# A change to a kernel

A Trainium2 kernel in Tile. Each change is traced through the code before it is run; then its result is given, and at the end why.

## The inputs

From the reference program:

~~~python
D_MODEL = 2048
BATCH = 1
SEQ = 512
DEPTH = 1
DEC_BATCH = 8
DEC_SEQ = 4
PAST_LEN = 4096
PAGE_SIZE = 128
D_MIX = D_MODEL
W_A = D_MIX // 2
W_B = D_MIX - W_A
HGRN_EXPAND = 128
H_A = W_A // HGRN_EXPAND
DK = HGRN_EXPAND
DV = W_A // H_A
CONV_W = 3
N_META = 16
CHUNK = 64
EPS = 1e-6
F_FLOOR = 1e-30
SPLITS = (W_A, W_A, W_A, W_A, W_B, W_B, W_B, W_B)
D_IN = sum(SPLITS)
kernel_name = "hymba_hgrn2_shortconv_decode_step"
_drawn_inputs = setup_inputs
def setup_inputs(seed: int = 0) -> dict:
    key = jax.random.key(seed)
    ks = jax.random.split(key, 12)
    f32 = jnp.float32
    return {
        "x_prompt": jax.random.normal(ks[0], (BATCH, SEQ, D_MODEL), f32),
        "x_sample": jax.random.normal(ks[1], (DEC_BATCH, DEC_SEQ, D_MODEL), f32),
        "state_hgrn": 0.5 * jax.random.normal(ks[2], (DEPTH, DEC_BATCH, H_A, DK, DV), f32),
        "state_conv": jax.random.normal(ks[3], (DEPTH, DEC_BATCH, CONV_W - 1, W_B), f32),
        "meta_tokens": jax.random.normal(ks[4], (N_META, D_MODEL), f32),
        "w_in": jax.random.normal(ks[5], (DEPTH, D_MODEL, D_IN), f32) * D_MODEL ** -0.5,
        "conv_w": jax.random.normal(ks[6], (DEPTH, CONV_W, W_B), f32) * CONV_W ** -0.5,
        "lb_param": 0.5 * jax.random.normal(ks[7], (DEPTH, H_A * DK), f32),
        "hgrn_norm_w": 1.0 + 0.02 * jax.random.normal(ks[8], (DEPTH, DV), f32),
        "w_out": jax.random.normal(ks[9], (DEPTH, D_MIX, D_MODEL), f32) * D_MIX ** -0.5,
        "pre_norm_w": 1.0 + 0.02 * jax.random.normal(ks[10], (DEPTH, D_MODEL), f32),
        "post_norm_w": 1.0 + 0.02 * jax.random.normal(ks[11], (DEPTH, D_MODEL), f32),
    }
def setup_inputs(seed=0):
    import zlib
    import numpy as np
    out = dict(_drawn_inputs(seed))
    spreads = {}
    factors = {}
    for name, (base, spread) in spreads.items():
        noise = np.random.default_rng([zlib.crc32(name.encode()), seed]).standard_normal(out[name].shape)
        drawn = base * np.exp(spread * noise) if base else spread * noise
        out[name] = __import__('jax').numpy.asarray(drawn.astype(out[name].dtype))
    for name, factor in factors.items():
        out[name] = (out[name] * factor).astype(out[name].dtype)
    return out
~~~

## The kernel

This version passes the check below.

~~~python
from contextlib import ExitStack
import concourse.bass as bass
import concourse.tile as tile
from concourse import mybir
from concourse.masks import make_identity
from concourse._compat import with_exitstack
F32 = mybir.dt.float32
F32R = mybir.dt.float32r
I32 = mybir.dt.int32
U8 = mybir.dt.uint8
AF = mybir.ActivationFunctionType
ALU = mybir.AluOpType
PSUM = bass.MemoryType.PSUM
P = 128
D = 2048
KT = D // P
SEQ = 512
NM = 16
NB = 8
TS = 4
NS = NB * TS
H = 8
LS = NM
L0 = NM + NS
TOK = NM + NS + SEQ
NOUT = NS + SEQ
HALF = L0 + SEQ // 2
W = SEQ // 2
MS = SEQ
EPS = 1e-6
FLOOR = 1e-30
KC = 8
LEVELS = (1, 2, 4, 8, 16, 32, 64)
KI = (0, 2, 1, 3)
QI = (2, 0, 3, 1)
EARLY = 7
class _InOrder:
    def __init__(self, tc, eng):
        self.tc, self.eng = tc, eng
    def __getattr__(self, name):
        op = getattr(self.eng, name)
        return lambda *a, **k: self.tc.keep_in_program_order(op(*a, **k))
@with_exitstack
def hymba_kernel(
    ctx: ExitStack,
    tc: tile.TileContext,
    x_prompt, x_sample, state_hgrn, state_conv, meta_tokens, w_in, conv_w, lb_param,
    hgrn_norm_w, w_out, pre_norm_w, post_norm_w, masks, bmask,
    y_prompt, y_sample, ns_hgrn_p, ns_conv_p, ns_hgrn_s, ns_conv_s,
):
    nc = tc.nc
    V, A, G, T = (_InOrder(tc, e) for e in (nc.vector, nc.scalar, nc.gpsimd, nc.tensor))
    const = ctx.enter_context(tc.tile_pool(name="const", bufs=1))
    wpool = ctx.enter_context(tc.tile_pool(name="wpool", bufs=1))
    mixp = ctx.enter_context(tc.tile_pool(name="mixp", bufs=1))
    ps_mm = ctx.enter_context(tc.tile_pool(name="ps_mm", bufs=3, space=PSUM))
    ps_lv = ctx.enter_context(tc.tile_pool(name="ps_lv", bufs=2, space=PSUM))
    ps_o = ctx.enter_context(tc.tile_pool(name="ps_o", bufs=1, space=PSUM))
    ps_tr = ctx.enter_context(tc.tile_pool(name="ps_tr", bufs=2, space=PSUM))
    xin = ExitStack()
    xpool = xin.enter_context(tc.tile_pool(name="xpool", bufs=1, side="right"))
    xh = xpool.tile([P, KT, TOK], F32R, name="xh")
    xl = xpool.tile([P, KT, TOK], F32R, name="xl")
    mixf = mixp.tile([P, KT, NOUT], F32, name="mixf")
    flat = mixf.rearrange("p e t -> p (e t)")
    pre = ExitStack()
    xr = pre.enter_context(tc.tile_pool(name="xr", bufs=1))
    XT = [(0, 96), (96, 200), (200, HALF), (HALF, HALF + P), (HALF + P, TOK)]
    xraw = [xr.tile([b - a, D], F32, name=f"xraw{i}") for i, (a, b) in enumerate(XT)]
    def load_x(i):
        a, b = XT[i]
        if i == 0:
            nc.sync.dma_start(xraw[0][L0:b], x_prompt[0, 0:b - L0])
            nc.sync.dma_start(wpr, pre_norm_w[0].rearrange("(r c) -> r c", c=P))
            nc.sync.dma_start(xraw[0][0:NM], meta_tokens)
            nc.sync.dma_start(xraw[0][LS:L0], x_sample.rearrange("b t d -> (b t) d"))
        else:
            nc.sync.dma_start(xraw[i], x_prompt[0, a - L0:b - L0])
    wts = {}
    raws = {}
    w2d = w_in[0]
    cols = [g * 1024 + i * P for i in range(H) for g in (1, 0, 2, 3, 5, 6, 4, 7)]
    nld = npr = 0
    def load_to(n):
        nonlocal nld
        while nld < min(n, len(cols) + KT):
            i = nld
            nld += 1
            src, c0 = (w2d, cols[i]) if i < len(cols) else (w_out[0], (i - len(cols)) * P)
            raws[i] = []
            for kc in range(KT // KC):
                raw = wpool.tile([P, KC, P], F32, name=f"raw_{i}_{kc}", tag="raw", bufs=4)
                nc.sync.dma_start(
                    raw,
                    src[kc * KC * P:(kc + 1) * KC * P, c0:c0 + P].rearrange("(k p) e -> p k e", p=P),
                )
                raws[i].append(raw)
    def prep_chunk(i, kc, sub):
        raw = raws[i][kc]
        wh = wpool.tile([P, KC, P], F32R, name=f"wh_{i}_{kc}", tag="wh", bufs=4)
        wl = wpool.tile([P, KC, P], F32R, name=f"wl_{i}_{kc}", tag="wl", bufs=4)
        A.copy(wh, raw)
        sub.tensor_tensor(wl, raw, wh.bitcast(F32), op=ALU.subtract)
        wts.setdefault(i, []).append((wh, wl))
    def prep_to(n):
        nonlocal npr
        load_to(n)
        while npr < min(n, len(cols) + KT):
            for kc in range(KT // KC):
                prep_chunk(npr, kc, V)
            raws.pop(npr)
            npr += 1
    ident = const.tile([P, P], F32, name="ident")
    make_identity(nc, ident)
    epst = const.tile([P, 1], F32, name="epst")
    V.memset(epst, EPS)
    mask = const.tile([P, 8, W], U8, name="mask")
    bm = const.tile([3 * NS, NB], F32, name="bm")
    cst = const.tile([P, 8, 18], F32, name="cst")
    lbp = xr.tile([8, P], F32, name="lbp")
    wpr = xr.tile([16, P], F32, name="wpr")
    rest = const.tile([32, P], F32, name="rest")
    V.memset(rest, 0.0)
    load_x(0)
    load_x(1)
    load_x(2)
    load_to(1)
    load_to(2)
    load_x(3)
    load_x(4)
    nc.sync.dma_start(lbp, lb_param[0].rearrange("(r c) -> r c", c=P))
    nc.sync.dma_start(rest[0:24], conv_w[0].rearrange("j (r c) -> (j r) c", c=P))
    nc.sync.dma_start(rest[24:25], hgrn_norm_w)
    scr = flat[0:NB * 2, 3 * D:3 * D + 1024]
    nc.sync.dma_start(scr, state_conv[0].rearrange("b j c -> (b j) c"))
    maskf = flat[:, 2 * D:2 * D + 1024].rearrange("p (l c) -> p l c", c=P)
    nc.sync.dma_start(maskf, masks)
    nc.sync.dma_start(bm, bmask)
    par = const.tile([P, P], F32, name="par")
    wpre = par[:, 0:16]
    lb = par[:, 32:40]
    oml = par[:, 40:48]
    hnw = par[:, 88:89]
    A.activation(par[:, 127:128], epst, AF.Sqrt)
    warm = ps_mm.tile([P, SEQ], F32, name="warm", tag="mm")
    for _ in range(8):
        T.matmul(warm[:, 0:P], ident, ident, start=True, stop=True)
    pt = ps_o.tile([P, SEQ], F32, name="pt_pre", tag="o")
    def cw(j, c):
        return par[:, 64 + j * 8 + c:64 + j * 8 + c + 1]
    def rsq(s, ss, n, p, scale):
        z = const.tile([P, 4], F32, name="rsq_z", tag="rsq_z", bufs=3)[:p, 0:n]
        u = const.tile([P, 4], F32, name="rsq_u", tag="rsq_u", bufs=3)[:p, 0:n]
        A.activation(s, ss, AF.Sqrt, bias=epst[0:p], scale=scale)
        V.tensor_scalar(z, ss, -0.5 * scale, -0.5 * EPS, op0=ALU.mult, op1=ALU.add)
        V.reciprocal(s, s)
        V.tensor_tensor(u, s, s, op=ALU.mult)
        V.tensor_tensor(u, u, z, op=ALU.mult)
        V.scalar_tensor_tensor(s, u, 1.5, s, op0=ALU.add, op1=ALU.mult)
    ssp = const.tile([P, 2, 5], F32, name="ssp")
    rst = const.tile([P, 5], F32, name="rst")
    ones = xpool.tile([P, P], F32, name="ones")
    rB = xpool.tile([P, TOK], F32, name="rB")
    r2B = xpool.tile([P, TOK], F32, name="r2B")
    V.memset(ones, 1.0)
    V.memset(ssp, 1.0)
    junk, junk2 = flat[:, 0:D // 2], flat[:, D:D + D // 2]
    def norm_x(i):
        n = XT[i][1] - XT[i][0]
        x = xraw[i]
        A.activation(junk[:n], x[:, 0:D // 2], AF.Square, accum_out=ssp[:n, 0, i:i + 1])
        V.scalar_tensor_tensor(junk2[:n], x[:, D // 2:D], 1.0, x[:, D // 2:D], op0=ALU.mult,
                               op1=ALU.mult, accum_out=ssp[:n, 1, i:i + 1])
    def scales(tiles):
        c0, c1 = XT[tiles[0]][0], XT[tiles[-1]][1]
        n = max(XT[i][1] - XT[i][0] for i in tiles)
        sl = slice(tiles[0], tiles[-1] + 1)
        ss, r = ssp[:n, 0, sl], rst[:n, sl]
        V.tensor_tensor(ss, ss, ssp[:n, 1, sl], op=ALU.add)
        rsq(r, ss, len(tiles), n, 1.0 / D)
        dgs = []
        for i in tiles:
            n = XT[i][1] - XT[i][0]
            dg = xr.tile([n, n], F32, name=f"dg{i}")
            V.tensor_scalar(dg, ident[0:n, 0:n], rst[:n, i:i + 1], None, op0=ALU.mult)
            dgs.append(dg)
        pr = ps_o.tile([P, SEQ], F32, name=f"pr{tiles[0]}", tag="o")
        def spread_():
            for i, dg in zip(tiles, dgs):
                a, b = XT[i]
                T.matmul(pr[:, a - c0:b - c0], ones[0:b - a], dg, start=True, stop=True)
            A.activation(rB[:, c0:c1], pr[:, 0:c1 - c0], AF.Copy)
            A.activation(r2B[:, c0:c1], pr[:, 0:c1 - c0], AF.Square)
        return spread_
    def turn_x(tiles, k):
        c0, c1 = XT[tiles[0]][0], XT[tiles[-1]][1]
        pool, tag = ((ps_tr, "tr"), (ps_lv, "lv"))[k % 2]
        pt = pool.tile([P, SEQ], F32, name=f"xt{tiles[0]}_{k}", tag=tag)[:, 0:c1 - c0]
        for i in tiles:
            a, b = XT[i]
            T.transpose(pt[:, a - c0:b - c0], xraw[i][:, k * P:(k + 1) * P], ident[0:b - a, 0:b - a])
        A.activation(xh[:, k, c0:c1], pt, AF.Identity, scale=wpre[:, k:k + 1])
        V.scalar_tensor_tensor(xl[:, k, c0:c1], pt, wpre[:, k:k + 1], xh[:, k, c0:c1].bitcast(F32),
                               op0=ALU.mult, op1=ALU.subtract)
    side = {"gen": None, "every": 0, "n": 0}
    def start(gen, every):
        side.update(gen=gen, every=every, n=0)
    def tick():
        side["n"] += 1
        if side["gen"] is not None and side["n"] % side["every"] == 0:
            if next(side["gen"], 0) == 0:
                side["gen"] = None
    def mmtile(n, lo, hf):
        c0, c1 = ((lo, HALF), (HALF, TOK))[hf]
        return ps_mm.tile([P, SEQ], F32, name=f"mm{n}_{hf}", tag="mm")[:, 0:c1 - c0], c0, c1
    def mmk(n, out, k):
        o, c0, c1 = out
        wh, wl = (t[:, k % KC, :] for t in wts[n][k // KC])
        T.matmul(o, wh, xh[:, k, c0:c1], start=(k == 0), stop=False)
        T.matmul(o, wh, xl[:, k, c0:c1], start=False, stop=False)
        T.matmul(o, wl, xh[:, k, c0:c1], start=False, stop=(k == KT - 1))
    def projh(n, lo, hf):
        out = mmtile(n, lo, hf)
        for k in range(KT):
            mmk(n, out, k)
            tick()
        if hf:
            wts.pop(n)
        return out[0]
    def pieces(hf, o, lo, q_order=False):
        e, od = (W, 0) if q_order else (0, W)
        base = HALF if hf else lo
        def part(c, n, off, rev):
            return o[:, c - base:c - base + n], rB[:, c:c + n], off, rev
        if hf == 0:
            return part(lo, L0 - lo, MS, 0), part(L0, P, e, 0), part(L0 + P, P, od, 1)
        return part(HALF, P, e + P, 0), part(HALF + P, P, od + P, 1)
    def dst(t, off, n, rev):
        r = t[:, off:off + n]
        return r[:, ::-1] if rev else r
    T.transpose(pt[:, 0:16], wpr, ident[0:16, 0:16])
    V.tensor_copy(wpre, pt[:, 0:16])
    norm_x(0)
    for k in range(KT):
        turn_x((0, 1), k)
        if k == 10:
            prep_chunk(0, 0, G)
        if k == 14:
            prep_chunk(0, 1, G)
    f0 = mmtile(0, 0, 0)
    for k in range(4):
        turn_x((2,), k)
    for k in range(KT):
        mmk(0, f0, k)
        if k + 4 < KT:
            turn_x((2,), k + 4)
    prep_chunk(1, 0, V)
    norm_x(1)
    prep_chunk(1, 1, G)
    norm_x(2)
    npr = 2
    q0 = mmtile(1, LS, 0)
    for k in range(8):
        mmk(1, q0, k)
    spread_ = scales((0, 1, 2))
    for k in range(8, KT):
        if k == 9:
            spread_()
        if k >= 10:
            turn_x((3, 4), k - 10)
        mmk(1, q0, k)
    f1 = mmtile(0, 0, 1)
    for k in range(KT):
        mmk(0, f1, k)
        if k + 6 < KT:
            turn_x((3, 4), k + 6)
    norm_x(3)
    norm_x(4)
    scales((3, 4))()
    V, A, G, T = nc.vector, nc.scalar, nc.gpsimd, nc.tensor
    T.transpose(pt[:, 32:40], lbp, ident[0:8, 0:8])
    V.tensor_copy(lb, pt[:, 32:40])
    lbm = const.tile([P, 8], F32, name="lbm")
    lbe = const.tile([P, 8], F32, name="lbe")
    V.tensor_tensor(lbm, lb, lb, op=ALU.max)
    V.tensor_tensor(lbm, lb, lbm, op=ALU.subtract)
    A.activation(lbe, lbm, AF.Sigmoid)
    A.activation(lbm, lbm, AF.Sigmoid, scale=-1.0)
    V.reciprocal(lbm, lbm)
    V.tensor_tensor(lbe, lbe, lbm, op=ALU.mult)
    V.reciprocal(lbm, lbe)
    V.tensor_tensor(lbe, lbe, lbm, op=ALU.mult)
    V.tensor_tensor(lb, lbe, lbe, op=ALU.subtract)
    V.tensor_scalar(oml, lb, -1.0, 1.0, op0=ALU.mult, op1=ALU.add)
    V.tensor_copy(mask[:, :, 0:P], maskf)
    V.tensor_copy(mask[:, :, P:W], maskf)
    cbuf = const.tile([P, 8, 16], F32, name="cbuf")
    def small_rest():
        pt = ps_o.tile([P, SEQ], F32, name="pt_rest", tag="o")
        T.transpose(pt[:, 0:32], rest, ident[0:32, 0:32])
        V.tensor_copy(par[:, 64:96], pt[:, 0:32])
        for c in range(8):
            T.transpose(pt[:, 128 + c * 16:144 + c * 16], scr[:, c * P:(c + 1) * P], ident[0:16, 0:16])
        V.tensor_copy(cbuf.rearrange("p c r -> p (c r)"), pt[:, 128:256])
    first = {(0, 0): f0[0], (1, 0): q0[0], (0, 1): f1[0]}
    pre.close()
    convp = xin.enter_context(tc.tile_pool(name="convp", bufs=1, side="right"))
    att = ExitStack()
    work = att.enter_context(tc.tile_pool(name="work", bufs=1))
    a_t = work.tile([P, 2 * W + P], F32, name="a_t")
    as_t = work.tile([NS, NS], F32, name="as_t")
    q_m = work.tile([P, NB * 36], F32, name="q_m")
    ssq = work.tile([P, 5], F32, name="ssq")
    for t in (a_t, as_t, q_m):
        G.memset(t, 0.0)
    G.memset(ssq, 1.0)
    def tl(name, n, bufs=1, p=P, dt=F32, pool=None):
        return (pool or work).tile([p, n], dt, name=name, tag=name, bufs=bufs)
    def pairs(t, m):
        return (t[:, 0:2 * (m + W)].rearrange("p (two s) -> p two s", two=2)[:, :, 0:W]
                .rearrange("p two (n q) -> p n two q", q=2 * m)[:, :, :, 0:m])
    def halves(t, m):
        return t.rearrange("p (n two m) -> p n two m", two=2, m=m)
    def spread(t, n, m):
        return t.rearrange("p two (n o) -> p n two o", o=1).to_broadcast([P, n, 2, m])
    def head(h, n0):
        f = tl("f", 640)
        kb = tl("kb", 640)
        prep_to(n0 + 2)
        for hf in range(2):
            o = first[n0, hf] if (n0, hf) in first else projh(n0, 0, hf)
            for src, r, off, rev in pieces(hf, o, 0):
                V.tensor_tensor(dst(f, off, src.shape[-1], rev), src, r, op=ALU.mult)
        fu, ku = f[:, 0:TOK], kb[:, 0:TOK]
        A.activation(ku, fu, AF.Sigmoid, scale=-1.0)
        A.activation(fu, fu, AF.Sigmoid)
        V.tensor_scalar(fu, fu, oml[:, h:h + 1], lb[:, h:h + 1], op0=ALU.mult, op1=ALU.add)
        V.tensor_scalar(fu, fu, FLOOR, None, op0=ALU.max)
        V.tensor_scalar(ku, ku, oml[:, h:h + 1], None, op0=ALU.mult)
        prep_to(n0 + 3)
        q = tl("q", 640)
        for hf in range(2):
            o = first[n0 + 1, hf] if (n0 + 1, hf) in first else projh(n0 + 1, LS, hf)
            for src, r, off, rev in pieces(hf, o, LS, True):
                V.tensor_tensor(dst(q, off, src.shape[-1], rev), src, r, op=ALU.mult)
        prep_to(n0 + 4)
        if h == 0:
            small_rest()
        vt = tl("vt", 624)
        for hf in range(2):
            o = projh(n0 + 2, 0, hf)
            for src, r, off, rev in pieces(hf, o, 0):
                V.tensor_tensor(dst(vt, off, src.shape[-1], rev), src, r, op=ALU.mult)
        A.copy(
            vt[:, MS + L0:624].rearrange("p (r t) -> p r t", r=2),
            vt[:, MS + NM:MS + L0].rearrange("p (o t) -> p o t", o=1).to_broadcast([P, 2, NS]),
        )
        g = tl("g", NOUT)
        start(attend(h, f, kb, q, vt, g), 6 if h == H - 1 else 8)
        prep_to(n0 + 5)
        for hf in range(2):
            o = projh(n0 + 3, LS, hf)
            c = slice(0, HALF - LS) if hf == 0 else slice(HALF - LS, NOUT)
            zs = tl("zs", HALF - LS, bufs=2, pool=convp)[:, 0:o.shape[-1]]
            V.tensor_tensor(g[:, c], o, rB[:, c.start + LS:c.stop + LS], op=ALU.mult)
            A.activation(zs, g[:, c], AF.Sigmoid)
            V.tensor_tensor(g[:, c], g[:, c], zs, op=ALU.mult)
    def attend(h, f, kb, q, vt, g):
        s0 = work.tile([P, NB, P], F32, name="s0", tag="s0", bufs=1)
        nc.gpsimd.dma_start(s0, state_hgrn[0, :, h].rearrange("b k v -> k b v"))
        vps = ps_tr.tile([P, SEQ], F32, name="vps", tag="tr")
        for j in range(4):
            T.transpose(vps[:, j * P:(j + 1) * P], vt[:, j * P:(j + 1) * P], ident)
        v = tl("v", SEQ)
        A.copy(v, vps)
        yield
        vps2 = ps_tr.tile([P, SEQ], F32, name="vps2", tag="tr")
        T.transpose(vps2[0:NM, 0:P], vt[:, MS:MS + NM], ident)
        T.transpose(vps2[0:3 * NS, P:2 * P], vt[:, MS + NM:624], ident)
        vm = tl("vm", P, p=NM)
        vs = tl("vs", P, p=NS)
        vh = tl("vh", P, p=3 * NS, dt=F32R)
        A.copy(vm, vps2[0:NM, 0:P])
        A.copy(vs, vps2[0:NS, P:2 * P])
        A.copy(vh, vps2[0:3 * NS, P:2 * P])
        V.tensor_tensor(vh[NS:2 * NS], vps2[NS:2 * NS, P:2 * P], vh[NS:2 * NS].bitcast(F32),
                        op=ALU.subtract)
        vbd = tl("vbd", NB * P, p=3 * NS, dt=F32R)
        V.tensor_tensor(
            vbd.rearrange("p (b v) -> p b v", b=NB),
            vh.bitcast(F32).rearrange("p (o v) -> p o v", o=1).to_broadcast([3 * NS, NB, P]),
            bm.rearrange("p (b o) -> p b o", o=1).to_broadcast([3 * NS, NB, P]), op=ALU.mult,
        )
        def level_s(li, m):
            pss = ps_tr.tile([P, SEQ], F32, name="lvs", tag="tr")[0:NS, 0:NS]
            T.matmul(pss, kb[:, MS + NM:MS + L0], q[:, MS:MS + NS], start=True, stop=True)
            mk = mask[0:NS, li, 0:NS]
            if m:
                V.copy_predicated(halves(as_t, m)[:, :, 1, :], halves(mk, m)[:, :, 1, :],
                                  halves(pss, m)[:, :, 1, :])
            else:
                V.copy_predicated(as_t, mk, pss)
        yield
        ps = ps_lv.tile([P, SEQ], F32, name="lv0", tag="lv")
        for r in range(4):
            kr = (r + 2) % 4
            T.matmul(ps[:, r * P:(r + 1) * P], kb[:, kr * P:(kr + 1) * P], q[:, r * P:(r + 1) * P],
                     start=True, stop=True)
        V.copy_predicated(
            a_t[:, 0:SEQ].rearrange("p (r c) -> p r c", c=P),
            mask[:, 0, 0:P].rearrange("p (o c) -> p o c", o=1).to_broadcast([P, 4, P]),
            ps.rearrange("p (r c) -> p r c", c=P),
        )
        level_s(0, 0)
        V.tensor_tensor(
            q[:, 0:SEQ].rearrange("p (h c) -> p h c", h=2), q[:, 0:SEQ].rearrange("p (h c) -> p h c", h=2),
            f[:, 0:SEQ].rearrange("p (h c) -> p h c", h=2)[:, ::-1, :], op=ALU.mult,
        )
        V.tensor_tensor(q[:, MS:MS + NS], q[:, MS:MS + NS], f[:, MS + NM:MS + L0], op=ALU.mult)
        kbs = tl("kbs", 3 * NS)
        p4 = None
        pm = f
        for li, m in enumerate(LEVELS):
            n = W // (2 * m)
            kc = tl("kc", W, bufs=2)
            A.copy(halves(kc, m), pairs(kb, m))
            yield
            ps = ps_lv.tile([P, SEQ], F32, name="lv", tag="lv")
            for j in range(2):
                T.matmul(ps[:, j * P:(j + 1) * P], kc[:, j * P:(j + 1) * P],
                         pairs(q, m)[:, j * n // 2:(j + 1) * n // 2], start=True, stop=True)
            V.copy_predicated(pairs(a_t, m), halves(mask[:, li + 1, :], m), halves(ps[:, 0:W], m))
            if m <= 2:
                level_s(li + 1, m)
            w = W // m
            pk = pm[:, 1:1 + 2 * (w - 1)].rearrange("p (two s) -> p two s", two=2)[:, :, ::2]
            pq = pm[:, 0:2 * (w + 1)].rearrange("p (two s) -> p two s", two=2)[:, ::-1, 0:w:2]
            V.tensor_tensor(pairs(kb, m), pairs(kb, m), spread(pk, n, m), op=ALU.mult)
            V.tensor_tensor(pairs(q, m), pairs(q, m), spread(pq, n, m), op=ALU.mult)
            if m <= 8:
                e = MS + (L0 if m <= 2 else NM)
                kv = halves(kb[:, MS:e], m)[:, :, 0, :]
                pv = pm[:, MS // m:e // m].rearrange("p (n two) -> p n two", two=2)
                V.tensor_tensor(kv, kv, pv[:, :, 1:2].to_broadcast([P, (e - MS) // (2 * m), m]), op=ALU.mult)
            if m <= 2:
                qv = halves(q[:, MS:MS + NS], m)[:, :, 1, :]
                pv = pm[:, (MS + NM) // m:(MS + L0) // m].rearrange("p (n two) -> p n two", two=2)
                V.tensor_tensor(qv, qv, pv[:, :, 0:1].to_broadcast([P, NS // (2 * m), m]), op=ALU.mult)
            end = {1: TOK, 2: TOK, 4: MS + NM}.get(m, MS)
            pn = tl(f"p{2 * m}", end // (2 * m) + 2)
            V.tensor_tensor(pn[:, 0:end // (2 * m)], pm[:, 0:end // m:2], pm[:, 1:end // m:2], op=ALU.mult)
            if 2 * m == TS:
                V.tensor_copy(
                    kbs.rearrange("p (r t) -> p r t", r=3),
                    kb[:, MS + NM:MS + L0].rearrange("p (o t) -> p o t", o=1).to_broadcast([P, 3, NS]),
                )
                V.tensor_copy(
                    q_m.rearrange("p (b s) -> p b s", s=36)[:, :, 0:TS],
                    q[:, MS:MS + NS].rearrange("p (b t) -> p b t", t=TS),
                )
                p4 = pn[:, (MS + NM) // TS:(MS + L0) // TS]
            pm = pn
        p128 = pm
        yield
        kps = ps_tr.tile([P, SEQ], F32, name="kps", tag="tr")
        for j in range(4):
            T.transpose(kps[:, j * P:(j + 1) * P], kb[:, j * P:(j + 1) * P], ident)
        kt = work.tile([P, 624], F32, name="kt", tag="vt")[:, 0:SEQ]
        A.copy(kt, kps)
        kps2 = ps_tr.tile([P, SEQ], F32, name="kps2", tag="tr")
        T.transpose(kps2[0:NM, 0:P], kb[:, MS:MS + NM], ident)
        T.transpose(kps2[0:3 * NS, P:2 * P], kbs, ident)
        ktm = tl("ktm", P, p=NM)
        kh = tl("kh", P, p=3 * NS, dt=F32R)
        A.copy(ktm, kps2[0:NM, 0:P])
        A.copy(kh, kps2[0:3 * NS, P:2 * P])
        V.tensor_tensor(kh[2 * NS:3 * NS], kps2[2 * NS:3 * NS, P:2 * P],
                        kh[2 * NS:3 * NS].bitcast(F32), op=ALU.subtract)
        st = work.tile([P, 5, P], F32, name="st", tag="st", bufs=1)
        yield
        dm = ps_tr.tile([P, SEQ], F32, name="dm", tag="tr")
        T.matmul(dm[:, 0:P], ktm, vm, start=True, stop=True)
        V.tensor_copy(st[:, 0, :], dm[:, 0:P])
        ds = ps_tr.tile([P, SEQ], F32, name="ds", tag="tr")
        for j in range(4):
            c = slice(j * P, (j + 1) * P)
            T.matmul(ds[:, c], kt[:, c], v[:, c], start=True, stop=True)
        for j in range(4):
            i = KI[j]
            V.scalar_tensor_tensor(st[:, j + 1, :], st[:, j, :], p128[:, i:i + 1],
                                   ds[:, i * P:(i + 1) * P], op0=ALU.mult, op1=ALU.add)
        nc.gpsimd.dma_start(ns_hgrn_p[0, 0, h], st[:, 4, :])
        yield
        po = ps_o.tile([P, SEQ], F32, name="po", tag="o")
        for j in range(4):
            c = slice(j * P, (j + 1) * P)
            cq = slice(QI[j] * P, (QI[j] + 1) * P)
            T.matmul(po[:, c], a_t[:, cq], v[:, KI[j] * P:(KI[j] + 1) * P], start=True, stop=False)
            T.matmul(po[:, c], q[:, cq], st[:, j, :], start=False, stop=True)
        sq = tl("f", 640)
        A.activation(sq[:, 0:SEQ], po, AF.Square)
        yield
        pso = ps_tr.tile([P, SEQ], F32, name="pso", tag="tr")
        po_s = pso[0:NS, 0:P]
        T.matmul(po_s, as_t, vs, start=True, stop=False)
        for b in range(NB):
            T.matmul(po_s, q_m[:, b * NS:(b + 1) * NS], s0[:, b, :], start=False, stop=(b == NB - 1))
        A.activation(sq[0:NS, SEQ:640], po_s, AF.Square)
        V.tensor_reduce(ssq[:, 0:4], sq[:, 0:SEQ].rearrange("p (j v) -> p j v", v=P),
                        axis=mybir.AxisListType.X, op=ALU.add)
        V.tensor_reduce(ssq[0:NS, 4:5], sq[0:NS, SEQ:640], axis=mybir.AxisListType.X, op=ALU.add)
        z, u, r = tl("rz", 5), tl("ru", 5), tl("rr", 5)
        V.tensor_scalar(z, ssq, 1.0 / P, EPS, op0=ALU.mult, op1=ALU.add)
        V.tensor_scalar(u.bitcast(I32), z.bitcast(I32), 1, None, op0=ALU.logical_shift_right)
        V.tensor_scalar(r.bitcast(I32), u.bitcast(I32), -1.0, float(0x5F3759DF), op0=ALU.mult, op1=ALU.add)
        for _ in range(3):
            V.tensor_tensor(u, r, r, op=ALU.mult)
            V.scalar_tensor_tensor(u, u, -0.5, z, op0=ALU.mult, op1=ALU.mult)
            V.scalar_tensor_tensor(r, u, 1.5, r, op0=ALU.add, op1=ALU.mult)
        V.tensor_tensor(
            sq[:, 0:SEQ].rearrange("p (j v) -> p j v", v=P), po.rearrange("p (j v) -> p j v", v=P),
            r[:, 0:4].rearrange("p (j o) -> p j o", o=1).to_broadcast([P, 4, P]), op=ALU.mult,
        )
        V.tensor_scalar(sq[0:NS, SEQ:640], po_s, r[0:NS, 4:5], None, op0=ALU.mult)
        V.tensor_tensor(s0, s0, p4.rearrange("p (b o) -> p b o", o=1).to_broadcast([P, NB, P]),
                        op=ALU.mult)
        for i in range(2):
            yield
            dss = ps_tr.tile([P, SEQ], F32, name="dss", tag="tr")
            T.matmul(dss, kh, vbd[:, i * SEQ:(i + 1) * SEQ], start=True, stop=True)
            V.tensor_tensor(s0[:, 4 * i:4 * i + 4, :], s0[:, 4 * i:4 * i + 4, :],
                            dss.rearrange("p (b v) -> p b v", v=P), op=ALU.add)
        nc.gpsimd.dma_start(ns_hgrn_s[0, :, h].rearrange("b k v -> k b v"), s0)
        yield
        yield
        mps = ps_tr.tile([P, SEQ], F32, name="mps", tag="tr")
        for j in range(4):
            T.transpose(mps[:, j * P:(j + 1) * P], sq[:, j * P:(j + 1) * P], ident)
        def quad(t):
            return t.rearrange("p (j two c) -> p j two c", two=2, c=P)
        for two in range(2):
            src = quad(mps)[:, :, two, ::-1] if two else quad(mps)[:, :, two, :]
            V.scalar_tensor_tensor(quad(mixf[:, h, NS:NOUT])[:, :, two, :], src, hnw,
                                   quad(g[:, NS:NOUT])[:, :, two, :], op0=ALU.mult, op1=ALU.mult)
        yield
        mps2 = ps_tr.tile([P, SEQ], F32, name="mps2", tag="tr")
        T.transpose(mps2[:, 0:NS], sq[0:NS, SEQ:640], ident[0:NS, 0:NS])
        V.scalar_tensor_tensor(mixf[:, h, 0:NS], mps2[:, 0:NS], hnw, g[:, 0:NS],
                               op0=ALU.mult, op1=ALU.mult)
    def conv(c, n0):
        lo = NM - 2
        prep_to(n0 + 2)
        cs = tl("cs", TOK - lo, pool=convp)
        for hf in range(2):
            o = projh(n0, lo, hf)
            c0 = hf * (HALF - lo)
            c1 = c0 + o.shape[-1]
            V.tensor_tensor(cs[:, c0:c1], o, r2B[:, c0 + lo:c1 + lo], op=ALU.mult)
        prep_to(n0 + 3)
        u = tl("u", SEQ + 2, pool=convp)
        us = convp.tile([P, NB, 6], F32, name="us", tag="us", bufs=1)
        V.tensor_copy(us[:, :, 0:2], cbuf[:, c, :].rearrange("p (b j) -> p b j", j=2))
        for hf in range(2):
            o = projh(n0 + 1, lo, hf)
            if hf == 0:
                V.tensor_tensor(u[:, 0:2], o[:, 0:2], cs[:, 0:2], op=ALU.mult)
                V.tensor_tensor(
                    us[:, :, 2:6], o[:, 2:2 + NS].rearrange("p (b t) -> p b t", t=TS),
                    cs[:, 2:2 + NS].rearrange("p (b t) -> p b t", t=TS), op=ALU.mult,
                )
                V.tensor_tensor(u[:, 2:2 + W], o[:, 2 + NS:], cs[:, 2 + NS:HALF - lo], op=ALU.mult)
            else:
                V.tensor_tensor(u[:, 2 + W:], o, cs[:, HALF - lo:], op=ALU.mult)
        y = tl("y", NOUT, pool=convp)
        yp = y[:, NS:NOUT]
        ysm = y[:, 0:NS].rearrange("p (b t) -> p b t", t=TS)
        for j in range(3):
            src = u[:, j:j + SEQ]
            ssrc = us[:, :, j:j + TS]
            if j == 0:
                V.tensor_scalar(yp, src, cw(j, c), None, op0=ALU.mult)
                V.tensor_scalar(ysm, ssrc, cw(j, c), None, op0=ALU.mult)
            else:
                V.scalar_tensor_tensor(yp, src, cw(j, c), yp, op0=ALU.mult, op1=ALU.add)
                V.scalar_tensor_tensor(ysm, ssrc, cw(j, c), ysm, op0=ALU.mult, op1=ALU.add)
        V.tensor_copy(cst[:, c, 0:2], u[:, SEQ:SEQ + 2])
        V.tensor_copy(cst[:, c, 2:18].rearrange("p (b j) -> p b j", j=2), us[:, :, 4:6])
        sls = (slice(0, HALF - LS), slice(HALF - LS, NOUT))
        V.tensor_tensor(y, y, rB[:, LS:TOK], op=ALU.mult)
        prep_to(n0 + 4)
        for hf in range(2):
            o = projh(n0 + 2, LS, hf)
            V.tensor_tensor(y[:, sls[hf]], o, y[:, sls[hf]], op=ALU.mult)
        prep_to(n0 + 5)
        gz = convp.tile([P, TOK - lo], F32, name="gz", tag="cs")
        for hf in range(2):
            o = projh(n0 + 3, LS, hf)
            zs = tl("zs", HALF - LS, bufs=2, pool=convp)[:, 0:o.shape[-1]]
            V.tensor_tensor(gz[:, sls[hf]], o, rB[:, sls[hf].start + LS:sls[hf].stop + LS], op=ALU.mult)
            A.activation(zs, gz[:, sls[hf]], AF.Sigmoid)
            V.tensor_tensor(gz[:, sls[hf]], gz[:, sls[hf]], zs, op=ALU.mult)
            V.tensor_tensor(mixf[:, 8 + c, sls[hf]], y[:, sls[hf]], gz[:, sls[hf]], op=ALU.mult)
    for i in range(H):
        head(i, 8 * i)
        conv(i, 8 * i + 4)
        assert side["gen"] is None
    att.close()
    opa = ctx.enter_context(tc.tile_pool(name="opa", bufs=1))
    mh = [opa.tile([P, NOUT], F32R, name=f"mh{e}") for e in range(EARLY)]
    ml = [opa.tile([P, NOUT], F32R, name=f"ml{e}") for e in range(EARLY)]
    SA = NS + W
    osplit = ((0, SA), (SA, NOUT))
    def split(e, c0, c1):
        A.copy(mh[e][:, c0:c1], mixf[:, e, c0:c1])
        V.tensor_tensor(ml[e][:, c0:c1], mixf[:, e, c0:c1], mh[e][:, c0:c1].bitcast(F32), op=ALU.subtract)
    for e in range(EARLY):
        split(e, 0, NOUT)
    xin.close()
    op = ctx.enter_context(tc.tile_pool(name="op", bufs=1, side="right"))
    mh += [op.tile([P, NOUT], F32R, name=f"mh{e}") for e in range(EARLY, KT)]
    ml += [op.tile([P, NOUT], F32R, name=f"ml{e}") for e in range(EARLY, KT)]
    for c0, c1 in osplit:
        for e in range(EARLY, KT):
            split(e, c0, c1)
    cso = op.tile([18, SEQ], F32, name="cso", tag="wpo", bufs=2)
    cso2 = op.tile([18, SEQ], F32, name="cso2", tag="wpo", bufs=2)
    for i, t in enumerate((cso, cso2)):
        pc = ps_tr.tile([P, SEQ], F32, name="pc", tag="tr")
        for c in range(4):
            T.transpose(pc[0:18, c * P:(c + 1) * P], cst[:, 4 * i + c, :], ident)
        A.copy(t, pc[0:18, :])
        cc = slice(i * SEQ, (i + 1) * SEQ)
        nc.gpsimd.dma_start(ns_conv_p[0, 0, :, cc], t[0:2])
        nc.gpsimd.dma_start(ns_conv_s[0, :, :, cc].rearrange("b j c -> (b j) c"), t[2:18])
    yts = op.tile([NS, D], F32, name="yts")
    RT = [(0, NS, yts)] + [(NS + i * P, NS + (i + 1) * P, flat[:, i * D:(i + 1) * D]) for i in range(4)]
    HR = ((1, 2, 0), (3, 4))
    acc = op.tile([P, 5, 5], F32, name="acc")
    V.memset(acc, 0.0)
    xs_ = {}
    def load_res(i):
        a, b, _ = RT[i]
        t = op.tile([P, D], F32, name="xres", tag="xres", bufs=4)[0:b - a]
        src = x_sample.rearrange("b t d -> (b t) d") if i == 0 else x_prompt[0, a - NS:b - NS]
        nc.gpsimd.dma_start(t, src)
        xs_[i] = t
    n0 = len(cols)
    yTs = ([], [])
    wpos = {}
    later = []
    def outp(d, hf):
        c0, c1 = osplit[hf]
        ps = ps_mm.tile([P, SEQ], F32, name="omm", tag="mm")
        o = ps[:, 0:c1 - c0]
        for e in range(KT):
            wh, wl = (t[:, e % KC, :] for t in wts[n0 + d][e // KC])
            T.matmul(o, wh, mh[e][:, c0:c1], start=(e == 0), stop=False)
            T.matmul(o, wh, ml[e][:, c0:c1], start=False, stop=False)
            T.matmul(o, wl, mh[e][:, c0:c1], start=False, stop=(e == KT - 1))
            if later and e >= 2:
                fn, *args = later.pop(0)
                fn(*args)
        if hf:
            wts.pop(n0 + d)
        yT = op.tile([P, c1 - c0], F32, name=f"yT{hf}", tag=f"yT{hf}", bufs=4)
        A.copy(yT, o)
        yTs[hf].append((d, yT))
    def turn_y(hf, slot):
        c0 = osplit[hf][0]
        ds_ = [d for d, _ in yTs[hf]]
        nd = len(ds_) * P
        off = ds_[0] * P
        wp = wpos[off // SEQ][:, off % SEQ:off % SEQ + nd]
        for i in HR[hf]:
            a, b, yt = RT[i]
            n = b - a
            pool, tag = ((ps_tr, "tr"), (ps_lv, "lv"))[i % 2]
            pt = pool.tile([P, SEQ], F32, name="yps", tag=tag)[0:n, 0:nd]
            for k, (_, yT) in enumerate(yTs[hf]):
                T.transpose(pt[:, k * P:(k + 1) * P], yT[:, a - c0:b - c0], ident)
            ys = yt[:, off:off + nd]
            A.activation(ys, pt, AF.Square, accum_out=acc[0:n, i, slot:slot + 1])
            V.tensor_tensor(ys, pt, wp[0:n], op=ALU.mult)
        yTs[hf].clear()
    def finish(hf):
        rows = HR[hf]
        if hf == 0:
            load_res(0)
        nr = len(rows)
        ss = op.tile([P, 3], F32, name="oss", tag="oss", bufs=2)[:, 0:nr]
        rs = op.tile([P, 3], F32, name="ors", tag="ors", bufs=2)[:, 0:nr]
        lo = min(rows)
        V.tensor_reduce(ss, acc[:, lo:lo + nr, :], axis=mybir.AxisListType.X, op=ALU.add)
        rsq(rs, ss, nr, P, 1.0 / D)
        for i in rows:
            a, b, yt = RT[i]
            n = b - a
            out = y_sample.rearrange("b t d -> (b t) d") if i == 0 else y_prompt[0, a - NS:b - NS]
            r = rs[0:n, i - lo:i - lo + 1]
            if hf == 0:
                V.scalar_tensor_tensor(yt, yt, r, xs_[i], op0=ALU.mult, op1=ALU.add)
                nc.sync.dma_start(out, yt)
                continue
            for c0, c1, e in ((0, 704, V), (1408, D, G), (704, 1408, V)):
                c = slice(c0, c1)
                if e is V:
                    V.scalar_tensor_tensor(yt[:, c], yt[:, c], r, xs_[i][:, c], op0=ALU.mult, op1=ALU.add)
                else:
                    A.activation(yt[:, c], yt[:, c], AF.Copy, scale=r)
                    G.tensor_tensor(yt[:, c], yt[:, c], xs_[i][:, c], op=ALU.add)
                (nc.sync if e is V else nc.scalar).dma_start(out[:, c], yt[:, c])
    def load_wpo(g):
        wpo = op.tile([P, SEQ], F32, name="wpo", tag="wpo", bufs=2)
        nc.gpsimd.dma_start(wpo, post_norm_w[:, g * SEQ:(g + 1) * SEQ].to_broadcast([P, SEQ]))
        wpos[g] = wpo
    for d in range(KT - 2):
        prep_to(n0 + d + 2)
        if d % 4 == 0:
            load_wpo(d // 4)
        for hf in range(2):
            outp(d, hf)
            if d % 4 == 3:
                later.append((turn_y, hf, d // 4))
    prep_to(n0 + KT)
    outp(KT - 2, 0)
    for i in (3, 4, 1, 2):
        load_res(i)
    outp(KT - 1, 0)
    later.append((turn_y, 0, 3))
    later.append((finish, 0))
    outp(KT - 2, 1)
    later.append((turn_y, 1, 3))
    outp(KT - 1, 1)
    turn_y(1, 4)
    finish(1)
_INS = ['x_prompt', 'x_sample', 'state_hgrn', 'state_conv', 'meta_tokens', 'w_in', 'conv_w',
        'lb_param', 'hgrn_norm_w', 'w_out', 'pre_norm_w', 'post_norm_w']
_OUTS = [((1, 512, 2048), 'float32'), ((8, 4, 2048), 'float32'), ((1, 1, 8, 128, 128), 'float32'),
         ((1, 1, 2, 1024), 'float32'), ((1, 8, 8, 128, 128), 'float32'), ((1, 8, 2, 1024), 'float32')]
def _constants():
    import numpy as np
    t = np.arange(P)
    m = np.zeros((P, 8, P), np.float32)
    m[:, 0] = np.eye(P, dtype=np.float32)
    for i, w in enumerate(LEVELS):
        ok = (t[:, None] // (2 * w) == t[None, :] // (2 * w)) & (t[:, None] // w != t[None, :] // w)
        m[:, i + 1] = ok
    b = (np.arange(3 * NS)[:, None] % NS // TS == np.arange(NB)[None, :]).astype(np.float32)
    return m, b
def kernel(**inputs):
    import numpy as _np
    import concourse.bacc as _bacc
    import concourse.tile as _tile
    from concourse import mybir as _mybir
    from concourse.bass_utils import run_bass_kernel_spmd as _run
    nc = _bacc.Bacc("TRN2", target_bir_lowering=False, num_devices=1)
    arrays, args = {}, []
    given = [(n, _np.ascontiguousarray(inputs[n])) for n in _INS]
    given += list(zip(("masks", "bmask"), _constants()))
    for name, a in given:
        arrays[f"in_{name}_dram"] = a
        args.append(nc.dram_tensor(f"in_{name}_dram", a.shape, _mybir.dt.from_np(a.dtype), kind="ExternalInput").ap())
    for i, (shape, dtype) in enumerate(_OUTS):
        dt = _mybir.dt.from_np(_np.dtype(dtype))
        args.append(nc.dram_tensor(f"out_{i}_dram", shape, dt, kind="ExternalOutput").ap())
    with _tile.TileContext(nc) as tc:
        hymba_kernel(tc, *args)
    r = _run(nc, [arrays], core_ids=[0])
    return tuple(r.results[0][f"out_{i}_dram"] for i in range(len(_OUTS)))
~~~

## The check

Each version is built for the chip and then run in the instruction-level simulator with its race detector on. The run must end, and the outputs must be finite and agree with the reference within bounds. A version can fail by a data race, a semaphore race, a deadlock, NaN or inf, wrong values, a read of memory that it has not written, or a refusal by the build. The simulator fills memory that was never written with NaN and refuses most reads of bytes that still belong to an earlier tile. Tile gives a tile its slot at its first write; tiles of one tag take their slots in the order in which the code first writes them, while other ready work may be reordered; a deadlock over slots is found when the kernel is built.

## Change 1, to the kernel above

~~~diff
--- before.py
+++ after.py
@@ -143,8 +143,10 @@
     hnw = par[:, 88:89]
     A.activation(par[:, 127:128], epst, AF.Sqrt)
     warm = ps_mm.tile([P, SEQ], F32, name="warm", tag="mm")
-    for _ in range(8):
-        T.matmul(warm[:, 0:P], ident, ident, start=True, stop=True)
+    def keep_busy(n):
+        for _ in range(n):
+            T.matmul(warm[:, 0:P], ident, ident, start=True, stop=True)
+    keep_busy(8)
     pt = ps_o.tile([P, SEQ], F32, name="pt_pre", tag="o")
     def cw(j, c):
         return par[:, 64 + j * 8 + c:64 + j * 8 + c + 1]
@@ -241,43 +243,47 @@
     T.transpose(pt[:, 0:16], wpr, ident[0:16, 0:16])
     V.tensor_copy(wpre, pt[:, 0:16])
     norm_x(0)
-    for k in range(KT):
+    KA = 7
+    for k in range(KA):
         turn_x((0, 1), k)
-        if k == 10:
-            prep_chunk(0, 0, G)
-        if k == 14:
+        keep_busy(0)
+    for k in range(KA):
+        turn_x((2,), k)
+    prep_chunk(0, 0, V)
+    f0 = mmtile(0, 0, 0)
+    mm_done = 0
+    for k in range(KA, KT):
+        turn_x((0, 1, 2), k)
+        if k == 9:
             prep_chunk(0, 1, G)
-    f0 = mmtile(0, 0, 0)
-    for k in range(4):
-        turn_x((2,), k)
-    for k in range(KT):
-        mmk(0, f0, k)
-        if k + 4 < KT:
-            turn_x((2,), k + 4)
-    prep_chunk(1, 0, V)
+        if k == 13:
+            prep_chunk(1, 0, G)
+        if k >= KA + 3:
+            mmk(0, f0, mm_done)
+            mm_done += 1
+    prep_chunk(1, 1, V)
     norm_x(1)
-    prep_chunk(1, 1, G)
     norm_x(2)
     npr = 2
+    for k in range(mm_done, KT):
+        mmk(0, f0, k)
     q0 = mmtile(1, LS, 0)
-    for k in range(8):
-        mmk(1, q0, k)
     spread_ = scales((0, 1, 2))
-    for k in range(8, KT):
-        if k == 9:
+    for k in range(KT):
+        if k == 11:
             spread_()
-        if k >= 10:
-            turn_x((3, 4), k - 10)
+        if k >= 9:
+            turn_x((3, 4), k - 9)
         mmk(1, q0, k)
     f1 = mmtile(0, 0, 1)
     for k in range(KT):
         mmk(0, f1, k)
-        if k + 6 < KT:
-            turn_x((3, 4), k + 6)
+        if k + 7 < KT:
+            turn_x((3, 4), k + 7)
     norm_x(3)
     norm_x(4)
     scales((3, 4))()
-    V, A, G, T = nc.vector, nc.scalar, nc.gpsimd, nc.tensor
+    pt = ps_tr.tile([P, SEQ], F32, name="pt_lb", tag="tr")
     T.transpose(pt[:, 32:40], lbp, ident[0:8, 0:8])
     V.tensor_copy(lb, pt[:, 32:40])
     lbm = const.tile([P, 8], F32, name="lbm")
@@ -292,6 +298,7 @@
     V.tensor_tensor(lbe, lbe, lbm, op=ALU.mult)
     V.tensor_tensor(lb, lbe, lbe, op=ALU.subtract)
     V.tensor_scalar(oml, lb, -1.0, 1.0, op0=ALU.mult, op1=ALU.add)
+    V, A, G, T = nc.vector, nc.scalar, nc.gpsimd, nc.tensor
     V.tensor_copy(mask[:, :, 0:P], maskf)
     V.tensor_copy(mask[:, :, P:W], maskf)
     cbuf = const.tile([P, 8, 16], F32, name="cbuf")
~~~

### Trace

1. Hunks in the diff's order.
 - Hunk 1 wraps the eight `warm` matmuls in `keep_busy(n)` and calls `keep_busy(8)`. It touches one `ps_mm` bank, tag "mm".
 - Hunk 2a reorders the prologue: `turn_x((0, 1), k)` for k 0..6, `turn_x((2,), k)` for k 0..6, then `turn_x((0, 1, 2), k)` for k 7..15. It touches tags "tr" and "lv" and `xh`/`xl`.
 - Hunk 2b moves the four `prep_chunk` calls and changes their engines (tags "wh" and "wl"), and places `f0` matmuls inside the turn loop.
 - Hunk 2c moves `spread_()` to k == 11 and changes the (3, 4) turn offsets to 9 and 7. It touches tag "o".
 - Hunk 2d gives the `lbp` transpose a new tile `pt_lb` in `ps_tr`, tag "tr".
 - Hunk 3 moves the rebinding of V, A, G, T to plain engines below the `lb` arithmetic.

2. `keep_busy` reads `T`, `warm` and `ident` as closure variables. `T` is rebound later, but both uses, `keep_busy(8)` and `keep_busy(0)`, come before that rebinding. `keep_busy(0)` emits nothing, so `warm` is last accessed by its eighth matmul and its slot is released there. Same eight instructions as before.

3. Is every (tile, k) pair of `xh` and `xl` written exactly once? Tiles 0 and 1 get k 0..6, tile 2 gets k 0..6, and all three get k 7..15. In the q0 loop, `k - 9` for k 9..15 gives 0..6. In the f1 loop, `k + 7 < KT` admits k 0..8, which gives 7..15. That is 16 k values for each tile group, with no gap and no repeat.

4. Does the three-tile turn fit its bank? `XT[0][0]` is 0 and `XT[2][1]` is HALF = 48 + 256 = 304. The view is `[:, 0:304]` of a 512-column fp32 tile, 1216 of 2048 bytes. The transposes write columns 0:96, 96:200 and 200:304, with 96, 104 and 104 input rows and matching identities. Together they cover all 304 columns that ScalarE and VectorE then read. The regions are disjoint and nothing accumulates across them, so the bank-wide clearing of written bits that the Trainium skill's PSUM page describes loses no data.

5. Names: `name=f"xt{tiles[0]}_{k}"`. The (0, 1) turns use xt0_0..6, the three-tile turns use xt0_7..15, tile 2 uses xt2_0..6, and the last group uses xt3_*. No name repeats.

6. Are weights ready before `mmk`? `prep_chunk(0, 0, V)` precedes the loop, and `prep_chunk(0, 1, G)` is issued at k == 9. The first `mmk(0, f0, 0)` comes at k = 10 and reads `wts[0][0]` and `xh[:, 0, 0:304]`, written in the two first loops. At k = 13 mm 3 runs, and at k = 15 mm 5 runs; `mm_done` ends at 6. The remaining loop runs 6..15; mm 8 onward reads `wts[0][1]`. `start` occurs at 0 and `stop` at 15, each once. In `wts[0]` chunk 0 is appended before chunk 1; likewise in `wts[1]`, at k == 13 and after the loop. The q0 loop runs 0..15 in one loop, after both.

7. Could interleaving f0's open group with transposes disturb its sums? f0 sits in a "mm" bank, while the transposes write "tr" and "lv" banks. Live tiles do not share a bank here, and TensorE writes land in issue order by the PSUM page. The group stays intact.

8. Slots of "raw", "wh" and "wl": `load_to(1)` and `load_to(2)` fill four raw tiles into four slots before any preparation. The four `wh` and four `wl` tiles take their four slots each. The next ones come from `prep_to(3)` in `head`, after `mmk(0, f1, ...)` has been issued; they wait for chunk 0 of weight 0, whose last reader is f1's loop, and that loop waits for nothing from `head`. No cycle.

9. "mm" has three slots: warm, f0, q0, f1. f1 takes warm's released slot. The fourth later tile, for `projh(2)`, waits on f0's readers in `head`, which need only `rB` from `scales`. The first-write order f0, q0, f1 matches the code. No stall without an exit.

10. Tag "o" has one slot: `pt_pre`, pr0, pr3, pt_rest, then the `po` of each head. Formerly `pt_pre` was also written by the later `lbp` transpose. Does moving that write help or harm? With `pt` rebound to `ps_tr`, `pt_pre`'s last access is `V.tensor_copy(wpre, pt[:, 0:16])`, so pr0 can take the slot. Were the `lbp` transpose still on `pt_pre` and now held in program order, pr0 would wait for an instruction behind itself; the line `pt = ps_tr.tile([P, SEQ], F32, name="pt_lb", tag="tr")` removes that cycle.

11. `pt_lb` takes its "tr" slot after xt3_14, whose readers are the A and V instructions of `turn_x((3, 4), 14)`, issued before `norm_x(3)`. The reader `V.tensor_copy(lb, pt[:, 32:40])` covers exactly the 8 columns that `T.transpose(pt[:, 32:40], lbp, ...)` writes from `lbp` [8, 128]. No unwritten byte is read. The next "tr" tile, `vps`, needs only that copy to finish.

12. Program-order stalls around `spread_`: at k = 9 and 10 the turns of (3, 4) enter before pr0's matmuls. Their V readers lie behind the V work of `scales`, which waits on its `Sqrt` activation. That activation is issued before those turns and depends on `norm_x(0..2)` alone. At k = 11 the pr0 matmuls need `dg`, written earlier on V, and the freed "o" slot. `rB` and `r2B` are read only from `head` onward. Every wait points backwards.

13. Sigmoid and reciprocal lines now go through `_InOrder`. Their operands are `lb`, `lbm`, `lbe` and `oml`, all written above their first reads; the values are unchanged. Then the plain rebinding precedes the mask copies and the memsets in `work`. `lbp` is read before `pre.close()`, so its tracked access precedes reuse of `xr`.

14. Are the engine swaps legal? `prep_chunk(1, 0, G)` and `prep_chunk(0, 1, G)` subtract SBUF tensors into SBUF, so GpSimd meets no PSUM. `prep_chunk(0, 0, V)` and `prep_chunk(1, 1, V)` do the same on VectorE. The subtraction and its dtypes are those of the other chunks.

15. Do earlier DMA needs create a circle? `prep_chunk(0, 0, V)` makes ScalarE wait on raw_0_0, a sync-queue load into a fresh slot that depends on no compute. The loads of tiles 3 and 4 go to their own `xr` tiles. Nothing on that queue waits for the prologue.

16. Weighing: coverage, accumulation flags, slot order and written columns all close. The riskiest new access is the `lbp` transpose now held in program order, closed by its own `pt_lb` tile in "tr". The forecast is that the version builds without a slot deadlock and agrees with the reference; the remaining doubt is an unseen slot interaction in the scheduler.

Verdict before the run: it passes the check (chance of passing: 92 in 100).

### Result

The version passed the check.

## Why change 1 passed

A near version deadlocked:

~~~text
DeadlockException: Deadlock detected!
Tile pr0_351 (needed by I-395, InstMatmult from kernel.py::42) is waiting for a slot of tag 'o' of pool 'ps_o' (bufs=1); all of that tag's slots are held by pt_pre_137.
Tile wh_2_0_604 (needed by I-606, InstTensorCopy from kernel.py::102) is waiting for a slot of tag 'wh' of pool 'wpool' (bufs=4); all of that tag's slots are held by wh_0_0_212, wh_0_1_235, wh_1_0_272, wh_1_1_297.
Tile raw_4_0_797 (needed by I-798, InstDMACopy from kernel.py::93) is waiting for a slot of tag 'raw' of pool 'wpool' (bufs=4); all of that tag's slots are held by raw_2_0_600, raw_2_1_602, raw_3_0_667, raw_3_1_669.
[cut]
~~~

From that version to this one:

~~~diff
--- before.py
+++ after.py
@@ -284,4 +284,5 @@
     norm_x(4)
     scales((3, 4))()
+    pt = ps_tr.tile([P, SEQ], F32, name="pt_lb", tag="tr")
     T.transpose(pt[:, 32:40], lbp, ident[0:8, 0:8])
     V.tensor_copy(lb, pt[:, 32:40])
~~~

The easiest place to break was the one-slot tag "o". In the near version `T.transpose(pt[:, 32:40], lbp, ident[0:8, 0:8])` still writes `pt_pre`, so that tile keeps the slot until `V.tensor_copy(lb, pt[:, 32:40])`. With the rebinding of V, A, G, T moved below this arithmetic, the transpose runs through `_InOrder` and is held behind every earlier T instruction, pr0's matmuls in `spread_()` among them. Those matmuls need the slot: a circle.

The message says so: pr0_351, needed by the matmul I-395, waits for "o", held by pt_pre_137. The wh_2_0_604 and raw_4_0_797 lines are likely consequences: the f1 matmuls that would free `wh_0_*` stand behind pr0 in T's order, the last readers of `wh_1_*` are the matmuls of `projh(1, LS, 1)` in `head`, whose "mm" slot waits for f0's readers and so for `rB` from pr0, and raw tiles are freed by the preparation that needs those `wh` slots.

The added `pt = ps_tr.tile([P, SEQ], F32, name="pt_lb", tag="tr")` ends `pt_pre` at the `wpre` copy. In the kernel before the change the rebinding to plain engines stood above the transpose, so it could be scheduled ahead of pr0. The rule comes from the code, the checker's slot rules and the message.

The trace in hindsight. The forecast was right. Step 10 decided it: it named the `pt_pre`/pr0 circle and its closing line, and the near version's run confirms it.

Step 11, "needs only that copy to finish", is false: "tr" has two slots, so `vps` can take the one xt3_14 leaves, and its transposes also need `vt`.

Step 9, "which need only `rB` from `scales`", is false: f0's readers also write `f` in `work`, a pool opened after `pre.close()`. Its "for `projh(2)`" is false too: the next "mm" tile after f1 is that of `projh(1, LS, 1)`, the second half of q, because `first` holds no (1, 1).

Step 12, "depends on `norm_x(0..2)` alone", is false: the `Sqrt` also reads `epst` and the sum added into `ssp`, which a memset filled.

Step 1, "changes their engines", is false for one of the four `prep_chunk` calls: `prep_chunk(0, 1, G)` keeps its engine.

Step 15, "Nothing on that queue waits for the prologue", is false: the raw loads of weight 2, also on `nc.sync`, wait for slots that the prologue's `prep_chunk` calls free.

None changes the outcome. The pass settles step 16's doubt about slots for the build; timing on a chip was not run.

To carry over. When a change puts an instruction under forced program order, check whether it uses a tile in a one-slot tag while an earlier instruction on the same engine needs that slot for the next tile.
